# A change to a kernel

A Trainium2 kernel in Tile. Each change is traced through the code before it is run; then its result is given, and at the end why.

## The inputs

From the reference program:

~~~python
D_MODEL = 1024
BATCH = 1
SEQ = 512
DEPTH = 1
GRID_W = 64
CTX_LEN = 256
BLK = 128
WINDOW = 128
ROPE_BASE = 10000.0
EPS = 1e-6
NEG = -1e30
A_HEADS = 8
A_KV = 2
A_DH = 64
B_GROUPS = 4
B_DG = 64
B_CHUNK = 128
C_HEADS = 4
C_DQ = 32
C_DV = 64
D_MIX = A_HEADS * A_DH + B_GROUPS * B_DG + C_HEADS * C_DV
OFF_AQ = 0
OFF_AK = OFF_AQ + A_HEADS * A_DH
OFF_AV = OFF_AK + A_KV * A_DH
OFF_BU = OFF_AV + A_KV * A_DH
OFF_BV = OFF_BU + B_GROUPS * B_DG
OFF_CQ = OFF_BV + B_GROUPS * B_DG
OFF_CK = OFF_CQ + C_HEADS * 2 * C_DQ
OFF_CV = OFF_CK + C_HEADS * 2 * C_DQ
D_IN = OFF_CV + C_HEADS * C_DV
MOE_GROUPS = 4
MOE_PER_GROUP = 4
N_EXPERTS = MOE_GROUPS * MOE_PER_GROUP
MOE_TOPK = 2
D_EXPERT = 512
DEPTH_2 = 2
N_MEM = 256
HEAD_DIM = 64
SWA_HEADS = 8
SWA_KV_HEADS = 2
SWA_GROUP = SWA_HEADS // SWA_KV_HEADS
SB_HEADS = 8
SB_BLOCK = 128
HGRN_HEAD_DIM = 128
HGRN_HEADS = D_MODEL // HGRN_HEAD_DIM
HGRN_CHUNK = 32
XA_HEADS = 4
XA_HEAD_DIM = D_MODEL // XA_HEADS
CONV_WIDTH = 3
def setup_inputs(seed=0):
    out = dict(first_inputs(seed))
    for name, value in second_inputs(seed + 1).items():
        if name != "x":
            out[name + "_2"] = value
    return out
def setup_inputs(seed=0):
    import zlib
    import numpy as np
    out = dict(_drawn_inputs(seed))
    spreads = {}
    factors = {'b_ada': 3.379,
     'g_mix': 8.0,
     'sink': 8.0,
     'bs_tok': 8.0,
     'g_tok': 8.0,
     'lam_q1': 64.0,
     'lam_k1': 6.348,
     'lam_q2': 8.0,
     'lam_k2': 8.0,
     'g_sub': 8.0,
     'g_ffn': 8.0,
     'b_rg': 8.0,
     'b_re': 8.0,
     'g_final': 3.455,
     'norm_cross_2': 8.0,
     'norm_mem_2': 8.0,
     'swa_q_norm_2': 8.0,
     'swa_k_norm_2': 8.0,
     'swa_sinks_2': 33.208,
     'hgrn_o_norm_2': 19.678,
     'xa_q_norm_2': 8.0,
     'xa_k_norm_2': 8.0,
     'norm_ffn_2': 4.41,
     'ffn_conv_b_2': 4.557}
    for name, (base, spread) in spreads.items():
        noise = np.random.default_rng([zlib.crc32(name.encode()), seed]).standard_normal(out[name].shape)
        drawn = base * np.exp(spread * noise) if base else spread * noise
        out[name] = __import__('jax').numpy.asarray(drawn.astype(out[name].dtype))
    for name, factor in factors.items():
        out[name] = (out[name] * factor).astype(out[name].dtype)
    return out
~~~

## The kernel

This version passes the check below. Parts that the changes do not touch are left out, as marked.

~~~python
import itertools
import math
from contextlib import ExitStack, contextmanager
import numpy as np
import concourse.bass as bass
import concourse.tile as tile
from concourse import mybir
F32 = mybir.dt.float32
F32R = mybir.dt.float32r
BF = mybir.dt.bfloat16
I32 = mybir.dt.int32
AF = mybir.ActivationFunctionType
OP = mybir.AluOpType
AX = mybir.AxisListType
PSUM = bass.MemoryType.PSUM
DRAM = bass.MemoryType.DRAM
D = 1024
S = 512
EPS = 1e-6
NEG = -1e30
CAP = 128
NOVER = 7
# ... lines 23 to 32 stand in the diff
        while done < n:
            if self.cur is None:
                self.cur = [*self.piece(), 0]
            hi, lo, at = self.cur
            m = min(4 - at, n - done)
            yield done, m, hi[:, at:at + m], lo[:, at:at + m]
            done += m
            self.cur = None if at + m == 4 else [hi, lo, at + m]
class K:
    def __init__(self, tc, a, es):
        self.tc, self.nc, self.a = tc, tc.nc, a
        p = lambda n, b, **kw: es.enter_context(tc.tile_pool(name=n, bufs=b, **kw))
        self.cst, self.pc, self.sm = p("cst", 1), None, None
        self.stg = p("stg", 3)
        self.whl = p("whl", 3)
        self.t8 = p("t8", 13)
        self.t2 = p("t2", 8)
        self.ps = p("ps", 4, space=PSUM)
        self.pm = p("pm", 4, space=PSUM)
        self.dr = p("dr", 1, space=DRAM)
        self.aside, self.aside_in_lin = None, 0
        self.ordered, self.tail = False, None
        self.kv, self.kvd, self.memr = {}, {}, None
        self.lo_engine = self.nc.vector
        self.consts()
    SETS = {"Ln": "natural_log_exp_and_others", "Exp": "natural_log_exp_and_others", "Silu": "silu_and_others",
            "Sigmoid": "sigmoid_and_others", "Sin": "trig_and_small", "Gelu_apprx_tanh": "gelu_apprx_tanh_and_others"}
    def act(self, out, in_, func, **kw):
        tc, nc = self.tc, self.nc
        name = str(func).split(".")[-1]
        want = self.SETS.get(name)
        if want is None:
            return nc.scalar.activation(out, in_, func, **kw)
        nosync = lambda i, prev: tc.add_manual_dep(
            i, prev.name, mybir.DependencyInfo(mybir.DependencyClass.NoSync, mybir.DependencyReason.DATA),
            reason="table set")
        if want != self.set_now:
            ld = nc.scalar.preload_act_table_set(want)
            for i in self.set_users:
                nosync(ld.ins, i)
            self.set_now, self.set_load, self.set_users = want, ld.ins, []
        r = nc.scalar.activation(out, in_, func, **kw)
        nosync(r.ins, self.set_load)
        self.set_users.append(r.ins)
        return r
    def after(self, i, prev):
        self.tc.add_manual_dep(i.ins, prev.ins.name, mybir.DependencyInfo(mybir.DependencyClass.NoSync, mybir.DependencyReason.DATA),
                               reason="order")
    def mm(self, *args, **kw):
        return self.queued(self.nc.tensor.matmul(*args, **kw))
    def tr(self, *args):
        return self.queued(self.nc.tensor.transpose(*args))
    def queued(self, i):
        if self.ordered:
            if self.tail is not None:
                self.after(i, self.tail)
            self.tail = i
        else:
            self.tail = None
        return i
    @contextmanager
    def in_order(self, on=True):
        was, self.ordered = self.ordered, on
        yield
# ... lines 97 to 109 left out
    def pack(self, name, queue=None):
        n = sum(w for _, w in PACKS[name])
        t = self.pc.tile([128, n], F32, name="c_" + name, tag="pack")
        (queue or self.nc.scalar).dma_start(t, self.a[name])
        at = {}
# ... lines 115 to 117 left out
    def consts(self):
# ... lines 119 to 121 left out
        self.ones = self.cst.tile([128, 128], F32, name="ones")
        nc.gpsimd.memset(self.ones, 1.0)
# ... lines 124 to 127 left out
        for l in range(2):
            c = self.colt[:, COLMAP[f"xa_kn{l}"]:COLMAP[f"xa_kn{l}"] + 2]
            nc.vector.tensor_scalar(c, c, 1 / 16, None, op0=OP.mult)
    def col(self, name, i=0):
        at = COLMAP[name] + i
        return self.colt[:, at:at + 1]
    def bank(self, dt=F32, shape=(128, 512)):
        return self.ps.tile(list(shape), dt, name="bk", tag="bk")
    def ms(self, dt=F32, shape=(128, 512)):
        return self.pm.tile(list(shape), dt, name="ms", tag="ms")
    def big(self, shape, dt=F32, name="b8"):
        return self.t8.tile([128] + list(shape), dt, name=name, tag="b8")
    def two(self, shape=(512,), dt=F32, name="b2"):
        return self.t2.tile([128] + list(shape), dt, name=name, tag="b2")
    def step(self):
        if self.aside is not None:
            aside, self.aside = self.aside, None
            self.aside = aside if next(aside, "end") != "end" else None
# ... lines 146 to 148 left out
    def load_piece(self, ap):
        nc = self.nc
        for _ in range(self.aside_in_lin):
            self.step()
        st = self.stg.tile([128, 4, 512], F32, name="stage", tag="st")
        nc.sync.dma_start(st, ap)
        hi = self.whl.tile([128, 4, 512], F32R, name="whi", tag="whi")
        lo = self.whl.tile([128, 4, 512], F32R, name="wlo", tag="wlo")
        nc.scalar.activation(hi, st, AF.Copy)
        self.lo_engine.tensor_tensor(lo, st, hi, op=OP.subtract)
        return hi, lo
# ... lines 160 to 162 left out
    def lin(self, *args, **kw):
        for _ in self.lin_steps(*args, **kw):
            pass
    def lin_steps(self, st, ngroups, kt, lhs, evac, weights_move=False, blocks=4, n=512, extra=None, first_k=True, late=()):
        nc = self.nc
        for g in range(ngroups):
            ps = [self.bank() for _ in range(blocks)]
            for k0, cnt, whi, wlo in st.chunks(kt):
# ... lines 171 to 197 left out
    def rstd(self, ps, scale, n=512, out=None):
        nc = self.nc
        m = self.two(name="ms_")[:, :n]
        nc.vector.tensor_scalar(m, ps, scale, EPS, op0=OP.mult, op1=OP.add)
        return self.root(m, n, out)
    def root(self, m, n=512, out=None):
        nc = self.nc
        r = self.two(name="rstd")[:, :n] if out is None else out
# ... lines 206 to 208 left out
        nc.scalar.activation(q, r, AF.Square)
# ... lines 210 to 212 left out
    def norm_r(self, xs, n=512):
        nc = self.nc
        acc = self.two(name="sqa")[:, :n]
        for k in range(8):
            if k == 0:
                nc.scalar.activation(acc, xs(k), AF.Square)
            else:
                sq = self.two(name="sq")[:, :n]
                nc.scalar.activation(sq, xs(k), AF.Square)
                if k < 7:
                    nc.vector.tensor_tensor(acc, acc, sq, op=OP.add)
        ps = self.ms()[:, :n]
        self.mm(ps, self.ones, acc, start=True, stop=False)
        self.mm(ps, self.ones, sq, start=False, stop=True)
        return self.rstd(ps, 1.0 / D, n)
    def norm_parts(self, xs, gain, n, shift, r):
        nc = self.nc
        per = 2048 // n
        his, los = ([self.big([per, n], F32R, name=f"h{w}") for _ in range(8 // per)] for w in ("hi", "lo"))
        def make(ks):
            for k in ks:
# ... lines 234 to 239 left out
    def norm_late(self, gain, tokens=False, again=None):
        nc = self.nc
        his = [self.big([4, 512], F32R, name="hhi") for _ in range(2)]
        los = [self.big([4, 512], F32R, name="hlo") for _ in range(2)]
        n = 1 if again is None else 2
        acc = [self.two(name="sqa") for _ in range(n)]
        for k in range(8):
# ... lines 247 to 249 left out
            sq = self.two(name="sq") if k or n > 1 else acc[0]
            nc.scalar.activation(sq, x, AF.Square)
            for i in range(n):
                if i:
                    nc.vector.scalar_tensor_tensor(acc[i], sq, again[:, k:k + 1], acc[i] if k else sq, op0=OP.mult,
                                                   op1=OP.add if k else OP.bypass)
                elif k:
                    (nc.gpsimd if n > 1 else nc.vector).tensor_tensor(acc[0], acc[0], sq, op=OP.add)
                elif n > 1:
                    nc.gpsimd.tensor_copy(acc[0], sq)
        rs, ts = [], []
        both = self.big([2, 512], F32, name="rnorms") if n > 1 else None
        for i in range(n):
            t = self.ms()
            self.mm(t, self.ones, acc[i], start=True, stop=True)
# ... lines 265 to 270 left out
            self.rstd(t, 1.0 / D, out=r)
            if i:
                nc.vector.tensor_tensor(r, r, rs[0], op=OP.mult)
            rs.append(r)
            if tokens:
                p = self.ms()[:, :4]
                for b in range(4):
                    self.mm(p[:, b:b + 1], acc[i][:, b * 128:(b + 1) * 128], self.ones[:, 0:1], start=True, stop=True)
# ... lines 279 to 288 left out
                ts.append(v)
# ... lines 290 to 297 left out
        nc.vector.scalar_tensor_tensor(q, v, -0.5, q, op0=OP.mult, op1=OP.mult)
        nc.vector.scalar_tensor_tensor(v, q, 1.5, r, op0=OP.add, op1=OP.mult)
    def ada_start(self):
        nc = self.nc
        self.mod = self.pc.tile([128, 2, 48], F32, name="mod")
        c2 = self.colt[:, COLMAP["c2"]:COLMAP["c2"] + 16].rearrange("p (k c) -> p k c", c=2)
        self.sc = self.pc.tile([128, 8, 32], F32, name="sc")
        nc.gpsimd.memset(self.sc, 0.0)
        self.act(self.sc[:, :, 0:2], c2, AF.Silu)
    def ada(self, rounds):
        nc = self.nc
        for r in rounds:
            ps = self.ms()
            for k in range(8):
                st = self.stg.tile([128, 4, 512], F32, name="stage", tag="st")
                nc.sync.dma_start(st, self.a["w_ada"][r * 8 + k])
                for j in range(4):
                    self.mm(ps[32 * j:32 * j + 32], self.sc[:, k], st[:, j], start=k == 0, stop=k == 7)
                if k < 7:
                    yield
            row = self.two(name="modr")
            nc.vector.tensor_copy(row, ps)
            t = self.ms()
            for b in range(4):
                self.tr(t[:, b * 128:(b + 1) * 128], row[:, b * 128:(b + 1) * 128], self.ident)
            tv = t.rearrange("p (b j r) -> p j b r", b=4, j=4)
            bias = self.colt[:, COLMAP["b_ada"] + r * 16:COLMAP["b_ada"] + r * 16 + 16]
            for c in range(2 if r == 0 else 1):
                nc.vector.tensor_tensor(self.mod[:, c, r * 16:(r + 1) * 16].rearrange("p (j b) -> p j b", j=4),
                                        tv[:, :, :, c], bias.rearrange("p (j b) -> p j b", j=4), op=OP.add)
            yield
    def gains(self, name, c, chunk):
        g = self.pc.tile([128, 8], F32, name=f"gain_{name}{c}")
        at = COLMAP[name]
        self.nc.vector.scalar_tensor_tensor(g, self.mod[:, c, chunk * 8:chunk * 8 + 8], 1.0, self.colt[:, at:at + 8],
                                            op0=OP.add, op1=OP.mult)
        return g
    def rope(self, out, ps, nh, r, n, cos, sin):
        nc = self.nc
        w = 2 * r * n
        t = self.two(name="rt")[:, :nh * w]
        nc.vector.tensor_tensor(out.rearrange("p (h d) -> p h d", h=nh), ps.rearrange("p (h d) -> p h d", h=nh),
                                cos[:, None, :].to_broadcast([128, nh, w]), op=OP.mult)
        tv = t.rearrange("p (h r s d) -> p h r s d", h=nh, r=r, s=2)
        pv = ps.rearrange("p (h r s d) -> p h r s d", h=nh, r=r, s=2)
        sv = sin.rearrange("p (r s d) -> p r s d", r=r, s=2)
        for e in range(2):
            nc.vector.tensor_tensor(tv[:, :, :, e], pv[:, :, :, 1 - e],
                                    sv[:, None, :, e].to_broadcast([128, nh, r, n]), op=OP.mult)
        nc.gpsimd.tensor_tensor(out, out, t, op=OP.add)
    def flip(self, src, nb, dst, scale=1.0):
        t = self.ms()
        for i in range(nb):
            self.tr(t[:, i * 128:(i + 1) * 128], src[:, i * 128:(i + 1) * 128], self.ident)
        self.nc.scalar.activation(dst, t[:, :nb * 128].rearrange("p (i t) -> p i t", i=nb), AF.Copy, scale=scale)
    def spill_x(self):
        self.xd = self.dr.tile([128, 8, 512], F32, name="xd")
        for i in range(2):
            self.nc.scalar.dma_start(self.xd[:, 4 * i:4 * i + 4], self.xs[i])
    def load_x(self, src=None):
        src = self.xd if src is None else src
        xs = [self.big([4, 512], F32, name=f"x{i}") for i in range(2)]
        for i in range(2):
# ... lines 361 to 367 stand in the diff
        maskA = k1("maskA")
        wsT = k1("wsT").rearrange("p (g q) -> p g q", g=4)
        rows = self.rows
        row = lambda n: rows[:, ROWMAP[n][0]:ROWMAP[n][0] + ROWMAP[n][1]]
        bd64 = k1("bd64")
        identr = self.pc.tile([128, 128], F32R, name="identr")
        nc.vector.tensor_copy(identr, self.ident)
# ... lines 375 to 383 stand in the diff
            nc.vector.scalar_tensor_tensor(sc_, row(f"lam_q{i + 1}"), 1.0, row(f"lam_k{i + 1}"), op0=OP.mult, op1=OP.mult,
                                           accum_out=lam[:, i:i + 1])
        self.act(lam[:, 0:2], lam[:, 0:2], AF.Exp)
        lam_init = 0.8 - 0.6 * math.exp(0.0)
        nc.vector.scalar_tensor_tensor(lam[:, 2:3], lam[:, 0:1], lam_init, lam[:, 1:2], op0=OP.add, op1=OP.subtract)
        gs = self.colt[:, COLMAP["g_sub"]:COLMAP["g_sub"] + 1]
        nc.vector.tensor_scalar(gs, gs, 1.0 - lam_init, None, op0=OP.mult)
        t = [self.big([2048], F32, name=n) for n in ("kva", "cvo")]
        ka, va = t[0][:, :768], t[0][:, 768:1536].rearrange("p (b d) -> p b d", b=6)
        cv = t[1][:, :1536].rearrange("p (b d) -> p b d", b=6)
# ... lines 394 to 400 stand in the diff
            if g > 1:
                return
            w = 256 if g else 512
            if k0 == 0:
                for b in range(2):
                    cps[b] = self.ms()
            for b in range(2):
                for j in range(cnt):
                    chi, clo = hc(k0 + j)
                    c = slice(b * 128, (b + 1) * 128)
                    k = k0 + j
                    self.mm(cps[b][:, :w], chi[:, c], whi[:, j, :w], start=k == 0, stop=False)
                    self.mm(cps[b][:, :w], chi[:, c], wlo[:, j, :w], start=False, stop=False)
                    self.mm(cps[b][:, :w], clo[:, c], whi[:, j, :w], start=False, stop=k == 7)
            if k0 + cnt == 8:
                for b in range(2):
                    evac_c(g, b, cps[b])
        def stack(src, dst, keys):
            for i in range(2):
                w = self.two(dt=F32R, name="cst")
                v = w.rearrange("p (m c s d) -> p m c s d" if keys else "p (m s c d) -> p m c s d", m=4, s=2, c=2)
                s = src[:, i * 128:(i + 1) * 128].rearrange("p (m d) -> p m d", m=4)[:, :, None, :].to_broadcast([128, 4, 2, 32])
                nc.scalar.activation(v[:, :, :, 0], s, AF.Copy)
                nc.vector.tensor_tensor(v[:, :, :, 1], s, v[:, :, :, 0], op=OP.subtract)
                t = self.ms(F32R)
                for m in range(4):
                    self.tr(t[:, m * 128:(m + 1) * 128], w[:, m * 128:(m + 1) * 128], identr)
                (nc.vector.tensor_copy if i else nc.scalar.copy)(dst(i), t.rearrange("p (m t) -> p m t", m=4))
        keys_at = lambda b: lambda i: ck[b // 2][:, 4 * i:4 * i + 4, (b % 2) * 128:(b % 2) * 128 + 128]
        def evac_c(g, b, ps):
            t = self.two(name="kc")
            if g == 0:
                nc.vector.tensor_copy(t[:, :128], ps[:, :128])
                flip(t, 1, ka[:, None, b * 128:(b + 1) * 128])
                nc.scalar.activation(va[:, b], ps[:, 128:256], AF.Copy)
                nc.scalar.activation(cv[:, b], ps[:, 256:512], AF.Copy)
            else:
                nc.vector.tensor_copy(t[:, :256], ps[:, :256])
                stack(t[:, :256], keys_at(b), True)
        def evac(g, b, ps):
            tok = slice(b * 128, (b + 1) * 128)
            if g == 0:
                t = self.two(name="kr")[:, :128]
                self.rope(t, ps[:, :128], 2, 2, 16, cosA[:, b], sinA[:, b])
                flip(t, 1, ka[:, None, 256 + b * 128:256 + (b + 1) * 128])
                nc.scalar.activation(va[:, 2 + b], ps[:, 128:256], AF.Copy)
                nc.scalar.activation(cv[:, 2 + b], ps[:, 256:512], AF.Copy)
            elif g == 1:
                t = self.two(name="cr")
                self.rope(t, ps, 16, 2, 8, cosC[:, b], sinC[:, b])
                stack(t[:, :256], keys_at(2 + b), True)
                stack(t[:, 256:], lambda i: cq[i][:, :, tok], False)
            elif g == 2:
                t = self.two(name="qr")
                self.rope(t, ps, 8, 2, 16, cosA[:, b], sinA[:, b])
                flip(t, 4, self.qa[:, :, tok], scale=0.125)
            else:
                self.act(self.uv[:, :, b], ps.rearrange("p (s d) -> p s d", s=2), AF.Gelu_apprx_tanh)
        self.aside, self.aside_in_lin = self.ada((1,)), 2
        lin = self.lin_steps(st, 4, 8, hx, evac, weights_move=True, extra=extra, late=(3,))
        for i, _ in enumerate(itertools.islice(lin, 18)):
            if i == 10:
                st.ahead = 1
# ... lines 464 to 467 left out
        def map_(n, h):
            p = ps_[n, h] = self.whl.tile([128, 2, 768], F32, name="cp", tag="wlo" if h % 2 else "whi")
            b = [self.ms() for _ in range(3)]
# ... lines 471 to 561 left out
        def gated():
# ... lines 563 to 570 left out
            for i in range(2):
                sq = self.two(name="vsq").rearrange("p (a d) -> p a d", a=8)
                nc.scalar.activation(sq, vg[:, 8 * i:8 * i + 8], AF.Square)
                nc.vector.tensor_reduce(var[:, 8 * i:8 * i + 8], sq, axis=AX.X, op=OP.add)
# ... lines 575 to 579 left out
            for gp in range(2):
                t = self.ms()
                for i in range(2):
# ... lines 583 to 585 left out
                    nc.vector.scalar_tensor_tensor(u[:, :, d], t[:, i * 256:(i + 1) * 256].rearrange("p (n d) -> p n d", n=4),
                                                   self.col("bs_tok", g), u[:, :, d], op0=OP.add, op1=OP.mult)
# ... lines 588 to 594 left out
        def maps_out():
            for f in range(2):
                sq = self.two(name="osq")
                nc.scalar.activation(sq, oc[f], AF.Square)
                t = self.ms()
                self.mm(t, bd64, sq, start=True, stop=True)
                r = self.rstd(t, 1 / 64)
# ... lines 602 to 618 left out
        for _ in range(4):
            self.step()
        map_(*todo[0])
        for i, (n, h) in enumerate(todo):
# ... lines 623 to 627 left out
            if i in (13,):
                next(win)
# ... lines 630 to 643 left out
        self.aside = self.ada((2,))
        for i, _ in enumerate(win):
            if i == 1:
                maps_out()
            next(side, None)
            self.step()
        for _ in side:
            pass
# ... lines 652 to 660 left out
        self.lin(Stream(self, self.a["w_out"]), 2, 8, yparts, add_gated)
# ... lines 662 to 674 left out
    def moe(self):
# ... lines 676 to 701 left out
        def steps(n):
            for _ in itertools.islice(aside, n):
                pass
# ... lines 705 to 708 left out
        hf = [self.big([4, 512], F32, name="h2f") for _ in range(2)]
# ... lines 710 to 770 left out
        self.mm(pp, trib, mb, start=True, stop=False)
# ... lines 772 to 808 left out
        slot = self.pc.tile([128, 2, 4], I32, name="slot")
# ... lines 810 to 865 left out
        def static(e):
            def job():
                if e % 4 == 0 and e:
                    lists(e // 4)
                return Stream(self, self.a["w_moe"][e]), idx[:, e:e + 1], moed[e * CAP:e * CAP + 128, :]
            return job
        def overflow(j, ei, ix):
            er = nc.values_load(ei[0:1, 0:1], engines=[mybir.EngineType.SP], min_val=0, max_val=15)
            w = self.a["w_moe"][bass.ds(er, 1)].rearrange("o n p a c -> (o n) p a c")
            return Stream(self, w), ix[:, 0:1], moed[bass.ds(j * CAP + 16 * CAP, CAP), :]
# ... lines 876 to 886 left out
        for b in range(4):
# ... lines 888 to 893 left out
            ys.append(rr)
# ... lines 895 to 899 left out
    def experts(self, jobs, h2d):
# ... lines 901 to 917 left out
        def prod(st, o, n, hi, lo):
            for k0, cnt, whi, wlo in st.chunks(n):
# ... lines 920 to 932 left out
        def down(e):
            st, _, out = todo[e]
# ... lines 935 to 940 left out
            for c in range(2):
                o = self.bank()
                prod(st, o, 4, lambda k: hh[:, k * 128:(k + 1) * 128], lambda k: hl[:, k * 128:(k + 1) * 128])
# ... lines 944 to 957 left out
    def rope_tables(self, k3):
# ... lines 959 to 986 left out
        for i in range(2):
# ... lines 988 to 994 left out
            tabs.append((tc_, ts_))
        return tabs
    def swa_sb(self):
# ... lines 998 to 1004 left out
        at, fin = COLMAP["norm_mix0"], COLMAP["g_final"]
# ... lines 1006 to 1018 left out
        def heads(ps, nh, b, tab, scale):
            sq = self.two(name="hsq")[:, :nh * 64]
            nc.scalar.activation(sq, ps, AF.Square)
            v = self.sm.tile([128, nh], F32, name=f"hv{nh}")
            nc.vector.tensor_reduce(v, sq.rearrange("p (h d) -> p h d", h=nh), axis=AX.X, op=OP.add)
# ... lines 1024 to 1031 left out
        def evac(g, b, ps):
            tok = slice(b * 128, (b + 1) * 128)
            if g == 0:
                raw = self.two(name="hraw")
                nc.scalar.copy(raw, ps)
                self.flip(heads(raw, 8, b, tabs[0], 0.125), 4, qa[:, :, tok])
# ... lines 1038 to 1041 left out
        st = Stream(self, self.a["w_abin"])
        self.lin(st, 2, 8, parts, evac, weights_move=True)
# ... lines 1044 to 1048 left out
        for k in range(8):
            nc.vector.scalar_tensor_tensor(self.x(k), self.x(k), self.col("g_final", k), r1, op0=OP.mult, op1=OP.mult)
        self.spill_x()
        def values():
            ps = [self.bank() for _ in range(4)]
            for s0, cnt, whi, wlo in st.chunks(4):
# ... lines 1055 to 1067 left out
        self.aside = itertools.chain(values(), self.lin_steps(st, 2, 8, parts, evac_f, first_k=False))
# ... lines 1069 to 1073 left out
        def window(n):
            o = self.ms()
            w = 256 if n else 128
            for g in range(2):
                r64 = slice(g * 64, g * 64 + 64)
                pp = []
                for hp in range(2):
# ... lines 1081 to 1100 left out
                    pp.append(p)
# ... lines 1102 to 1113 left out
        def sticks(hb):
            A, C = [], []
            mm = lambda o, l, r, s, e: self.mm(o, l, r, start=s, stop=e, skip_group_check=True)
            def scores(o, h, kb, first):
                r64 = slice(h * 64, h * 64 + 64)
                return mm(o, kb_[r64, hb, kb * 128:(kb + 1) * 128], qb[r64, hb, kb * 128:], first, False)
            def second(o, h, kb, prev):
                self.after(scores(o, h, kb, False), prev)
            def fails(z, diag, e=None):
# ... lines 1123 to 1126 left out
                self.act(e, e, AF.Ln, bias=self.ones[:, 0:1])
# ... lines 1128 to 1141 left out
            for h in range(2):
                z = self.ms()
                second(z[:, 384:], h, 3, scores(z[:, :384], h, 1, True))
                A.append((z, fails(z, dA)))
# ... lines 1146 to 1148 left out
            for h in range(2):
                z = self.bank()
                scores(z, h, 0, True)
                C.append((z, fails(z, dC)))
            rest = []
# ... lines 1154 to 1181 left out
        self.lin(Stream(self, self.a["w_about"]), 2, 8,
                 lambda k: (ya[0][:, k], ya[1][:, k]) if k < 4 else (yb[0][:, k - 4], yb[1][:, k - 4]), self.add_x)
    def hgrn(self):
# ... lines 1185 to 1204 left out
        for i in range(2):
            t = self.pc.tile([128, 4, 128], F32, name=f"st{i}")
            nc.gpsimd.memset(t, 0.0)
            sts.append(t)
        parts, (rn,), rt = self.norm_late(lambda k: self.col("norm_mix1", k), tokens=True)
        self.spill_x()
        st = Stream(self, self.a["w_hin"])
        y = [self.big([4, 512], F32, name=f"hy{i}") for i in range(2)]
        def project(qt, res):
# ... lines 1214 to 1231 left out
            yield from self.lin_steps(st, 1, 8, parts, evac, first_k=qt == 0, late=(0,))
        def project_vg(v, gt):
            ps = [self.bank() for _ in range(4)]
            for k0, cnt, whi, wlo in st.chunks(8):
# ... lines 1236 to 1262 left out
        def chain(qt, P, kk, q, sf, v, gt):
            banks = [[self.ms() for _ in range(2)] for _ in range(2)]
# ... lines 1265 to 1276 left out
            for l in range(7):
# ... lines 1278 to 1280 left out
                X = [self.two(name=f"hx") for _ in range(2)]
                Pv, Sv, qv, kv = vw(P), vw(sf), vw(q), vw(kk)
                nb = 512 // B
                for h in range(2):
# ... lines 1285 to 1287 left out
                    nc.gpsimd.tensor_tensor(xw[:, :, 0], kv[:, hm, 0], Sv[:, hm, 0], op=OP.mult)
# ... lines 1289 to 1309 left out
            for h in range(2):
# ... lines 1311 to 1352 left out
                sq = self.two(name="hosq")
                nc.scalar.activation(sq, o, AF.Square)
                t = self.ms()
                self.mm(t, self.ones, sq, start=True, stop=True)
                nc.vector.scalar_tensor_tensor(y[hh // 4][:, hh % 4], o, self.col("o_norm"), gt[:, h], op0=OP.mult, op1=OP.mult)
                m = both[:, h]
                nc.vector.tensor_scalar(m, t, 1 / 128, EPS, op0=OP.mult, op1=OP.add)
                means.append(m)
# ... lines 1361 to 1363 left out
                w = y[qt // 2][:, (qt * 2 + h) % 4]
                nc.vector.tensor_tensor(w, w, self.root(means[h]), op=OP.mult)
        res = {}
        for _ in project(0, res):
            pass
        yp = []
        def parts_of(qt):
            for k in (2 * qt, 2 * qt + 1):
                self.split(yp[k // 4][0][:, k % 4], yp[k // 4][1][:, k % 4], y[k // 4][:, k % 4])
        def out_steps():
            for i in range(2):
                yp.append([self.big([4, 512], F32R, name=f"hyp{i}{j}") for j in range(2)])
            for qt in range(3):
                parts_of(qt)
            yield from self.lin_steps(Stream(self, self.a["w_hout"]), 2, 8,
                                      lambda k: (yp[k // 4][0][:, k % 4], yp[k // 4][1][:, k % 4]), self.add_x)
        for qt in range(3):
            self.aside = itertools.chain(project_vg(*res[qt][4:]), project(qt + 1, res))
            means = chain(qt, *res[qt])
            self.finish()
            finish(qt, means)
        self.load_x()
        out = out_steps()
        self.aside = itertools.chain(project_vg(*res[3][4:]), itertools.islice(out, 6))
        finish(3, chain(3, *res[3]))
        self.finish()
        parts_of(3)
        for _ in out:
            pass
    def mem_parts(self, l):
        nc = self.nc
        mt = self.big([8, 256], F32, name="mem")
        nc.sync.dma_start(mt, self.a["memT"])
        hi, lo = self.big([8, 256], F32R, name="mhi"), self.big([8, 256], F32R, name="mlo")
        for k in range(8):
            g = self.col(f"norm_mem{l}", k)
            nc.scalar.activation(hi[:, k], mt[:, k], AF.Copy, scale=g)
            nc.vector.scalar_tensor_tensor(lo[:, k], mt[:, k], g, hi[:, k], op0=OP.mult, op1=OP.subtract)
        return lambda k: (hi[:, k], lo[:, k]), mt
    def mem_factor(self, mt):
        nc = self.nc
        self.memr = self.cst.tile([128, 256], F32, name="memr")
        self.memt = self.cst.tile([128, 2], F32, name="memt")
        acc = self.two(name="sqa")[:, :256]
        for k in range(8):
            sq = self.two(name="sq")[:, :256] if k else acc
            nc.scalar.activation(sq, mt[:, k], AF.Square)
            if k:
                nc.gpsimd.tensor_tensor(acc, acc, sq, op=OP.add)
        ps = self.ms()
        self.mm(ps[:, :256], self.ones, acc, start=True, stop=True)
        for b in range(2):
            self.mm(ps[:, 256 + b:257 + b], acc[:, b * 128:(b + 1) * 128], self.ones[:, 0:1], start=True, stop=True)
        self.rstd(ps[:, :256], 1.0 / D, 256, out=self.memr)
        nc.vector.tensor_scalar(self.memt, ps[:, 256:258], 1.0 / D, EPS, op0=OP.mult, op1=OP.add)
        self.small_rstd(self.memt, 2)
    def mem_kv(self, *args):
        for _ in self.mem_kv_steps(*args):
            pass
    def mem_kv_steps(self, l, parts, half):
        nc = self.nc
        if l not in self.kvd:
            self.kvd[l] = self.dr.tile([2, 128, 2048], F32, name=f"kvd{l}")
        raw, sqs = {}, {}
        out = None
        def ev_k(g, m, ps):
            raw[m] = w = self.two(name="kraw")[:, :256]
            nc.vector.tensor_tensor(w, ps[:, :256], self.memr, op=OP.mult)
# ... lines 1432 to 1445 stand in the diff
        if half == 0:
            out = self.big([8, 256], F32, name=f"kh{l}")
            yield from self.lin_steps(st, 2, 8, parts, ev_k, n=256)
        else:
            out = self.big([2, 1024], F32, name=f"vv{l}")
            yield from self.lin_steps(st, 2, 8, parts, ev_v, weights_move=True, blocks=2)
        nc.scalar.dma_start(self.kvd[l][half], out.rearrange("p a b -> p (a b)"))
    def load_kv(self, l):
        kh = self.big([8, 256], F32, name=f"kh{l}")
        vv = self.big([2, 1024], F32, name=f"vv{l}")
        self.nc.scalar.dma_start(kh.rearrange("p a b -> p (a b)"), self.kvd[l][0])
        self.nc.scalar.dma_start(vv.rearrange("p a b -> p (a b)"), self.kvd[l][1])
        self.kv[l] = (kh, vv)
    def cross(self, l):
        nc = self.nc
        kh, vv = self.kv[l]
        parts, (rn,), _ = self.norm_late(lambda k: self.col(f"norm_cross{l}", k))
        q = [self.big([4, 512], F32, name="xq") for _ in range(2)]
        sqs = {}
        def ev_q(g, m, ps):
            (nc.vector.tensor_copy if m % 2 else nc.scalar.copy)(q[g][:, m], ps)
            sq = sqs[m] = self.two(name="qsq")
            nc.scalar.activation(sq, q[g][:, m], AF.Square)
            if m % 2:
                nc.gpsimd.tensor_tensor(sq, sq, sqs[m - 1], op=OP.add)
                t = self.ms()
                self.mm(t, self.ones, sq, start=True, stop=True)
                v = self.two(name="qv")
                nc.vector.tensor_tensor(v, t, rn, op=OP.mult)
                nc.vector.tensor_tensor(v, v, rn, op=OP.mult)
                r = self.rstd(v, 1.0 / 256)
                nc.vector.tensor_tensor(r, r, rn, op=OP.mult)
                for b in range(2):
                    w = q[g][:, m - 1 + b]
                    nc.vector.scalar_tensor_tensor(w, w, self.col(f"xa_qn{l}", b), r, op0=OP.mult, op1=OP.mult)
        ohi, olo = [], []
        def head(h):
            if h % 2 == 0:
                ohi.append(self.big([4, 512], F32R, name="ohi"))
                olo.append(self.big([4, 512], F32R, name="olo"))
            qh = lambda b: q[h // 2][:, (h % 2) * 2 + b]
            m = self.sm.tile([128, 4], F32, name="xm")
            p = [self.two(name="xp").rearrange("p (n k) -> p n k", n=2) for _ in range(2)]
            den = self.sm.tile([128, 4], F32, name="xden")
            for n2 in range(2):
                s = self.ms()
                for n in (2 * n2, 2 * n2 + 1):
                    for b in range(2):
                        self.mm(s[:, (n % 2) * 256:(n % 2 + 1) * 256], qh(b)[:, n * 128:(n + 1) * 128],
                                         kh[:, h * 2 + b], start=b == 0, stop=b == 1)
                nc.vector.tensor_reduce(m[:, 2 * n2:2 * n2 + 2], s.rearrange("p (n k) -> p n k", n=2), axis=AX.X,
                                        op=OP.max, negate=True)
                for n in (2 * n2, 2 * n2 + 1):
                    self.act(p[n2][:, n % 2], s[:, (n % 2) * 256:(n % 2 + 1) * 256], AF.Exp, bias=m[:, n:n + 1],
                             accum_out=den[:, n:n + 1])
            yield
            nc.vector.reciprocal(den, den)
            for n in range(4):
                pn = p[n // 2][:, n % 2]
                nc.vector.tensor_scalar(pn, pn, den[:, n:n + 1], None, op0=OP.mult)
            pt = []
            for b in range(2):
                t = self.ms()
# ... lines 1509 to 1512 left out
                pt.append(w)
# ... lines 1514 to 1522 left out
        def heads(h):
            for _ in itertools.zip_longest(head(h), head(h + 1)):
                self.step()
        qs = self.lin_steps(Stream(self, self.a[f"w_xq{l}"]), 2, 8, parts, ev_q)
        for _ in itertools.islice(qs, 9):
            pass
        self.aside = qs
        heads(0)
        self.finish()
        out = self.lin_steps(Stream(self, self.a[f"w_xo{l}"]), 2, 8,
                             lambda k: (ohi[k // 4][:, k % 4], olo[k // 4][:, k % 4]), self.add_x)
        self.aside = itertools.islice(out, 4)
        heads(2)
        self.finish()
        for _ in out:
            pass
    def add_x(self, g, m, ps):
        x = self.x(g * 4 + m)
        self.nc.vector.tensor_tensor(x, x, ps, op=OP.add)
    def ffn(self, l):
        nc = self.nc
        parts, (rn,), _ = self.norm_late(lambda k: self.col(f"norm_ffn{l}", k))
        up = Stream(self, self.a[f"w_up{l}"])
        down = Stream(self, self.a[f"w_dn{l}"])
        for g0, g1 in ((0, 6), (6, 11)):
            act = {}
            us = {}
            def ev(g, m, ps, g0=g0):
                G = g0 + g
                f = G * 2 + (m % 2) + (22 if m >= 2 else 0)
                u, w = self.two(name="u"), self.sm.tile([128, 512], F32, name="uw")
                nc.vector.tensor_tensor(w, ps, rn, op=OP.mult)
                nc.scalar.activation(u, w, AF.Identity, bias=self.col(f"conv_b{l}", f),
                                     scale=self.col(f"conv_w2{l}", f))
                nc.vector.scalar_tensor_tensor(u[:, 1:], w[:, :511], self.col(f"conv_w1{l}", f), u[:, 1:],
                                               op0=OP.mult, op1=OP.add)
                nc.vector.scalar_tensor_tensor(u[:, 2:], w[:, :510], self.col(f"conv_w0{l}", f), u[:, 2:],
                                               op0=OP.mult, op1=OP.add)
                if m < 2:
                    self.act(u, u, AF.Silu)
                    us[m] = u
                else:
                    if m == 2:
                        act[G] = self.big([2, 2, 512], F32R, name="act")
                    nc.gpsimd.tensor_tensor(u, u, us[m - 2], op=OP.mult)
                    self.split(act[G][:, m - 2, 0], act[G][:, m - 2, 1], u)
            self.lin(up, g1 - g0, 8, parts, ev, first_k=g0 == 0)
            self.lin(down, 2, 2 * (g1 - g0),
                     lambda k, g0=g0: (act[g0 + k // 2][:, k % 2, 0], act[g0 + k // 2][:, k % 2, 1]), self.add_x)
def build(tc, a):
    with ExitStack() as es:
        k = K(tc, a, es)
        with k.phase("mix"):
            mem, mt = k.mem_parts(0)
            k.ada_start()
            ada = k.ada((0,))
            kv = k.mem_kv_steps(0, mem, 0)
            for i in range(4):
                next(kv)
                for _ in range(2):
                    next(ada, None)
                if i == 1:
                    k.load_x(a["xT"])
                elif i == 2:
# ... lines 1587 to 1605 stand in the diff
            k.swa_sb()
        with k.phase("cross"):
            k.load_kv(0)
            k.cross(0)
        with k.phase("ffn0"):
            k.ffn(0)
        with k.phase("hgrn"):
            k.hgrn()
        with k.phase("cross1"):
            k.load_kv(1)
            k.cross(1)
        with k.phase("ffn1"):
            k.ffn(1)
        for i in range(2):
            tc.nc.sync.dma_start(a["out"][:, 4 * i:4 * i + 4], k.xs[i])
COLMAP = {}
def _colbuild():
    at = 0
    for name, n in COLS:
        COLMAP[name] = at
        at += n
    return at
COLS = [("c2", 16), ("b_ada", 48), ("g_mix", 8), ("g_ffn", 8), ("g_sub", 1), ("bs_tok", 4), ("g_final", 8), ("o_norm", 1)]
PACKS = {"k1": [("cosA", 256), ("sinA", 256), ("cosC", 128), ("sinC", 128), ("maskA", 384), ("wsT", 512), ("bd64", 128)],
         "k2": [("w_r", 160), ("triS", 128), ("iota", 128), ("misc", 172)],
         "k3": [("inv", 32), ("swa", 128), ("maskS", 256), ("triS", 128), ("ntri", 128), ("none", 128)],
         "k4": [("maskH", 192), ("lb", 16)]}
MISC = {"prio": 0, "tok": 4, "base": 12, "kval": 76}
ROWMAP, NROW = {}, 0
for _n, _w in (("lam_q1", 32), ("lam_k1", 32), ("lam_q2", 32), ("lam_k2", 32), ("sink", 8), ("g_tok", 256), ("b_r", 20)):
    ROWMAP[_n] = (NROW, _w)
    NROW += _w
for _l in range(2):
    COLS += [(f"norm_mix{_l}", 8), (f"norm_mem{_l}", 8), (f"xa_kn{_l}", 2), (f"norm_cross{_l}", 8), (f"xa_qn{_l}", 2), (f"norm_ffn{_l}", 8),
             (f"conv_b{_l}", 44), (f"conv_w0{_l}", 44), (f"conv_w1{_l}", 44), (f"conv_w2{_l}", 44)]
NCOL = _colbuild()
def slices(w, groups):
    K_ = w.shape[0]
    out = []
    for cols in groups:
        s = w[:, cols].reshape(K_ // 128, 128, 512)
        out.append(s)
    s = np.concatenate(out)
    pad = -len(s) % 4
    assert not pad
    return np.ascontiguousarray(s.reshape(-1, 4, 128, 512).transpose(0, 2, 1, 3))
def cols512(n):
    return [np.arange(i, i + 512) for i in range(0, n, 512)]
def fl(x):
    return np.ascontiguousarray(x.T.reshape(-1, 128, x.shape[0]).transpose(1, 0, 2))
def host(i):
    o, parts_ = {}, {}
    g = lambda n: np.asarray(i[n])
    o["ident"] = np.eye(128, dtype=np.float32)
    o["xT"], o["ctxT"] = fl(g("x")[0]), fl(g("ctx")[0])
    o["w_ada"] = np.ascontiguousarray(g("w_ada")[0].reshape(8, 128, 3, 4, 512).transpose(2, 0, 1, 3, 4)).reshape(24, 128, 4, 512)
    ar = np.arange
    qperm = np.concatenate([ar(64) + 64 * (gg * 4 + j) for j in range(4) for gg in range(2)])
    o["w_in"] = slices(g("w_in")[0], [np.concatenate([ar(512, 768), ar(1792, 2048)]),
                                      np.concatenate([ar(1536, 1792), ar(1280, 1536)]), qperm, ar(768, 1280)])
    o["w_out"] = slices(g("w_out")[0][np.concatenate([ar(768, 1024), ar(512, 768), qperm])], cols512(1024))
    t = ar(S)
    for nm, n in (("A", 16), ("C", 8)):
        inv = np.float32(10000.0) ** (-ar(n, dtype=np.float32) / np.float32(n))
# ... lines 1670 to 1679 left out
    parts_["bd64"] = np.kron(np.eye(2), np.ones((64, 64))).astype(np.float32)
# ... lines 1681 to 1697 left out
    for l in range(2):
        cols[f"norm_mem{l}"] = g("norm_mem_2")[l]
        cols[f"xa_kn{l}"] = g("xa_k_norm_2")[l]
# ... lines 1701 to 1706 left out
        kv = g("xa_w_kv_2")[l]
        o[f"w_xkv{l}"] = slices(kv, cols512(2048))
# ... lines 1709 to 1715 left out
        for k0, k1 in ((0, 12), (12, 22)):
            for c in range(2):
                s.append(dn[k0 * 128:k1 * 128, c * 512:(c + 1) * 512].reshape(k1 - k0, 128, 512))
# ... lines 1719 to 1756 left out
    for k_, its in PACKS.items():
# ... lines 1758 to 1760 left out
def kernel(**inputs):
# ... lines 1762 to 1773 left out
    got = r.results[0]["out_0"]
    return np.ascontiguousarray(got.transpose(2, 1, 0).reshape(1, S, D))
~~~

## The check

Each version is built for the chip and then run in the instruction-level simulator with its race detector on. The run must end, and the outputs must be finite and agree with the reference within bounds. A version can fail by a data race, a semaphore race, a deadlock, NaN or inf, wrong values, a read of memory that it has not written, or a refusal by the build. The simulator fills memory that was never written with NaN and refuses most reads of bytes that still belong to an earlier tile. Tile gives a tile its slot at its first write; tiles of one tag take their slots in the order in which the code first writes them, while other ready work may be reordered; a deadlock over slots is found when the kernel is built. The race detector takes semaphore waits and drains, with what follows from them, as order. Queue order serves between TensorE's matmuls and transposes, except in the row-tile case below; on another engine it does not order a compute instruction's write after an earlier compute instruction's read, whatever the distance. It also counts as data races, when nothing orders them, two engines on one PSUM bank and 32-partition quadrant, reads included; two matmuls from different row tiles of one tiling mode into one bank and quadrant; and two Pool instructions in which different Q7 cores both read or both write the same 16 partitions, the cores being counted from each operand's start partition. A wait on an engine's compute instruction covers its earlier compute instructions. Most reads of SBUF or PSUM bytes last written under another tensor's name are refused, padding included.

## Change 1, to the kernel above

~~~diff
--- before.py
+++ after.py
@@ -23,10 +23,12 @@
 class Stream:
     def __init__(self, k, ap, ahead=0):
         self.k, self.ap, self.i, self.ahead, self.cur, self.got = k, ap, 0, ahead, None, []
+    def fetch(self):
+        self.got.append(self.k.load_piece(self.ap[self.i]))
+        self.i += 1
     def piece(self):
         while len(self.got) <= self.ahead and self.i < self.ap.shape[0]:
-            self.got.append(self.k.load_piece(self.ap[self.i]))
-            self.i += 1
+            self.fetch()
         return self.got.pop(0)
     def chunks(self, n):
         done = 0
@@ -361,7 +363,7 @@
             self.nc.sync.dma_start(xs[i], src[:, 4 * i:4 * i + 4])
         self.xs = xs
         self.x = lambda j: xs[j // 4][:, j % 4]
-    def first(self):
+    def first(self, rest):
         nc = self.nc
         k1 = self.pack("k1", nc.sync)
         cosA, sinA, cosC, sinC = (k1(n).rearrange("p (b d) -> p b d", b=4) for n in ("cosA", "sinA", "cosC", "sinC"))
@@ -375,9 +377,14 @@
         gx, gc = self.gains("g_mix", 0, 1), self.gains("g_mix", 1, 1)
         hx, make_x = self.norm_parts(self.x, lambda k: gx[:, k:k + 1], 512, lambda k: self.mod[:, 0, k:k + 1], self.rx)
         hc, make_c = self.norm_parts(self.ct, lambda k: gc[:, k:k + 1], 256, lambda k: self.mod[:, 1, k:k + 1], self.rc)
-        for ks in (range(4), range(4, 8)):
-            make_x(ks)
-            make_c(ks)
+        st = Stream(self, self.a["w_in"])
+        st.fetch()
+        make_x(range(4))
+        make_c(range(4))
+        for _ in rest:
+            pass
+        make_x(range(4, 8))
+        make_c(range(4, 8))
         lam = self.pc.tile([128, 4], F32, name="lam")
         sc_ = self.two(name="lamt")[:, :32]
         for i in range(2):
@@ -394,7 +401,6 @@
         oc = [v[:, 1536:] for v in t]
         ck = [self.big([8, 256], F32R, name="ckT") for _ in range(3)]
         cq = [self.big([4, 512], F32R, name="cqT") for _ in range(2)]
-        st = Stream(self, self.a["w_in"])
         cps = {}
         flip = self.flip
         def extra(g, k0, cnt, whi, wlo):
@@ -1432,14 +1438,14 @@
             sq = self.two(name="ksq")[:, :256]
             nc.scalar.activation(sq, w, AF.Square)
             sqs[m] = sq
-            if m % 2:
-                q = self.ms()[:, :256]
-                self.mm(q, self.ones, sqs[m - 1], start=True, stop=False)
-                self.mm(q, self.ones, sq, start=False, stop=True)
-                r = self.rstd(q, 1.0 / 256, 256)
-                for b in range(2):
-                    nc.vector.scalar_tensor_tensor(out[:, g * 4 + m - 1 + b], raw[m - 1 + b],
-                                                   self.col(f"xa_kn{l}", b), r, op0=OP.mult, op1=OP.mult)
+            if m == 3:
+                q = self.ms()
+                for i in range(4):
+                    self.mm(q[:, (i // 2) * 256:(i // 2 + 1) * 256], self.ones, sqs[i], start=i % 2 == 0, stop=i % 2 == 1)
+                r = self.rstd(q, 1.0 / 256)
+                for i in range(4):
+                    nc.vector.scalar_tensor_tensor(out[:, g * 4 + i], raw[i], self.col(f"xa_kn{l}", i % 2),
+                                                   r[:, (i // 2) * 256:(i // 2 + 1) * 256], op0=OP.mult, op1=OP.mult)
         def ev_v(g, m, ps):
             nc.scalar.activation(out[:, m, g * 512:(g + 1) * 512], ps, AF.Copy, scale=self.memt[:, m:m + 1])
         st = Stream(self, self.a[f"w_xkv{l}"][4 * half:4 * half + 4])
@@ -1587,19 +1593,20 @@
                     ct = k.big([8, 256], F32, name="ctx")
                     tc.nc.sync.dma_start(ct, a["ctxT"])
                     k.ct = lambda j: ct[:, j]
+                if i == 3:
+                    next(ada, None)
+                    break
+                for _ in range(3 + i % 2):
+                    next(kv, None)
                 if i == 0:
                     k.mem_factor(mt)
-                for _ in range(3 + i % 2):
-                    next(kv, None)
                 if i == 1:
                     k.rx = k.norm_r(k.x)
                 elif i == 2:
                     k.rc = k.norm_r(k.ct, 256)
-            for _ in kv:
-                pass
             k.rows = k.const("rows", queue=tc.nc.sync)
             with k.phase("first"):
-                k.first()
+                k.first(kv)
             with k.phase("moe"):
                 k.moe()
         with k.phase("swa"):
~~~

### Trace

1. Hunks in order.
 - `Stream.fetch` is split out of `piece`. It touches tags `st`, `whi`, `wlo` (3 slots each).
 - `first` takes `rest`. `st` for `w_in` is made earlier and fetches one piece; the remaining kv steps run between `make_x(range(4))`/`make_c(range(4))` and the second halves. This touches tags `b8`, `b2`, `bk`, `ms`.
 - The old `st = Stream(...)` line goes.
 - `ev_k` now works once per group of four, at `m == 3`: one `ms` bank of 512 columns, four matmuls, one 512-wide `rstd`, four multiplies. It touches `b2` and `ms`.
 - `build` runs kv steps before `mem_factor`, stops kv at i = 3 after one step, and passes the rest to `first`.

2. Stream count. `fetch` appends piece 0 and sets `i` to 1. The first `piece()` finds `len(self.got) <= self.ahead` as 1 <= 0, false, and pops it. Later calls find 0 <= 0 and load. Nothing is skipped or loaded twice, and `st.ahead = 1` at i == 10 works as before. The name `st` exists before `lin_steps` uses it.

3. Does the early fetch run out of `whi`/`wlo` slots? `w_xkv` gives 4 pieces of four k each. kv steps per trip are 1+3, 1+4, 1+3, 1, a total of 14. The yields stand in omitted lines. The old counts 4, 9, 13, 18 fit nine per group, and `islice(qs, 9)` before `heads(0)` fits group 0 being finished at nine. Step 14 is then k = 4 of group 1, with the last kv piece loaded. Live are that piece and the fetched one, 2 of 3. If the last kv piece were instead loaded inside `rest`, the count is still at most 3. This closes.

4. Is `self.memr` None when `ev_k` first runs? At i = 0 four kv steps precede `mem_factor`. With the spacing above that is k = 0 to 3 of group 0, with no evacuation. Group 0 evacuates at step 9, in trip i = 1, after `mem_factor` has created `memr`. The yield lines are left out, but the printed counts agree with this.

5. ada. Eight steps, two per trip for four trips: seven yields for k < 7, and the eighth after the writes of `self.mod`. The extra `next(ada, None)` only ends the generator. `gains` reads `mod` afterwards, so it is written. This closes.

6. PSUM in `ev_k`. `q` is `[128, 512]` F32, 2 KiB, one bank. i = 0 starts columns 0:256 and i = 1 ends them; i = 2 starts columns 256:512 and i = 3 ends them. The Trainium skill's PSUM page says `first_mm` clears bits over the whole bank but no data. The first group is complete when the i = 2 matmul clears, provided that this order holds. All four write one tile in one bank, in program order on TensorE, and Tile tracks dependences by bank. The values survive. Columns 0:256 serve m = 0, 1 and columns 256:512 serve m = 2, 3; `xa_kn` index `i % 2` matches the old `b`. The arithmetic closes.

7. `b8` count in `first`, which now has kv unfinished: mhi, mlo, kh0, x0, x1, ctx, four tiles for `hx` (per = 4, two hi and two lo) and two for `hc`. That is 12 of 13. `mt` is released after `mem_factor`. After `rest`, mhi, mlo and kh0 are released by the last matmul and the DMA to `kvd`, as they were before the later tiles of the old version. This closes.

8. `b2` count, 8 slots. In group 0 (step 9, before `norm_r`), raw[0..3] and sqs[0..3] are allocated. The squares can be released by their matmuls, which need only their own squares, so the scheduler may run them once each square exists. Then come `m = self.two(name="ms_")` and `r = self.two(name="rstd")`, while all four `raw` stay live because their readers need `r`. That is 6, and 7 if root's `q` is also a `b2` tile. It fits.

9. Group 1. When does it evacuate relative to `rx` and `rc`? `k.rx = k.norm_r(k.x)` and `k.rc = k.norm_r(k.ct, 256)` return `self.rstd(ps, 1.0 / D, n)` with `out=None`, so both are `b2` tiles. Their last readers are the `make_x(range(4, 8))` and `make_c(range(4, 8))` calls, now placed after `for _ in rest`. Both are live across group 1's evacuation. Live: rx, rc, raw[0], raw[1], raw[2], raw[3] = 6. The squares pass through the two remaining slots: sq0 and sq1 go to their matmuls, then sq2 and sq3. That part does not block. Then `ms_` makes 7 and `rstd` makes 8.

10. Does `root` need one more? Its visible line is `nc.scalar.activation(q, r, AF.Square)`, with q as wide as r, here 512. The twin lines in `small_rstd` read v, q and r together: `scalar_tensor_tensor(q, v, -0.5, q...)`, then `(v, q, 1.5, r...)`. The Newton step therefore holds m, r and q at once. The line that allocates q is left out. Its neighbours take width-n tiles from `self.two`, and if q does too the demand is 2 + 4 + 3 = 9 against 8.

11. Can any of the nine be released first? raw[0..3] wait for the final `r`, hence for q. m is read after q. rx and rc wait for the second half of `make_x`/`make_c`, which come later in code. Those could run ahead only if they write no new `b2` tile, since first writes of one tag keep code order. The body of `make` is left out; a temporary is likely, because hi and lo are both derived from a scaled and shifted value. With a `b2` temporary it stands behind q in the tag, and the cycle is closed: q waits for a slot, rx waits for make, make waits behind q.

12. The same count on the version before: in group 1, rx and rc 2, raw of one pair 2, and m, r, q 3, a total of 7 of 8. It fits with q in `b2`. The batching adds two live `raw` tiles, which takes the demand over the limit by exactly one.

13. `ones`, `sq` and `raw` are written before use under their own names. Vector reading `ps` from PSUM with `memr` from SBUF is unchanged, and r's slices are SBUF. Nothing illegal is added.

14. Weighing. Streams, PSUM groups, `b8`, ada and the order of `memr` hold. The one fault is the `b2` tag: nine tiles needed at once in group 1's `rstd`, with eight slots. It rests on two omitted lines, where q and make's temporary are allocated; both point to `self.two`. If either lies elsewhere the version runs clean. A slot cycle is found when the kernel is built, ahead of any value, so the forecast is a deadlock.

Verdict before the run: it deadlocks (chance of passing: 34 in 100).

### Result

The version deadlocked.

~~~text
DeadlockException: Deadlock detected!
Tile rq_643 (needed by I-644, InstActivation from kernel.py::211) is waiting for a slot of tag 'b2' of pool 't2' (bufs=8); all of that tag's slots are held by kraw_500, kraw_597, kraw_613, kraw_629, ms__638, rstd_369, rstd_475, rstd_640.
Tile bk_925 (needed by I-947, InstMatmult from kernel.py::84) is waiting for a slot of tag 'bk' (without tag= or offset=, a tile's tag is its name) of pool 'ps' (bufs=4); all of that tag's slots are held by bk_698, bk_699, bk_700, bk_701.
Tile whi_1061 (needed by I-1063, InstActivation from kernel.py::159) is waiting for a slot of tag 'whi' (without tag= or offset=, a tile's tag is its name) of pool 'whl' (bufs=3); all of that tag's slots are held by whi_1035, whi_791, whi_943.
Tile stage_1756 (needed by I-1757, InstDMACopy from kernel.py::156) is waiting for a slot of tag 'st' of pool 'stg' (bufs=3); all of that tag's slots are held by stage_1059, stage_1352, stage_1434.
If the tiles on a line above must be live at the same time, raise bufs= for their tag or give some of them another tag.
  line 1778, in kernel: with tile.TileContext(nc) as tc:
~~~

## Trying a fix

Steps 9 to 11 found this. The `b2` line's holders are rstd_369 and rstd_475 (rx, rc), kraw_500, kraw_597, kraw_613, kraw_629, ms__638 and rstd_640; rq_643 is the ninth. Keeping the raw keys in `out` frees four slots and keeps the batching.

~~~diff
--- before.py
+++ after.py
@@ -1434,5 +1434,5 @@
         out = None
         def ev_k(g, m, ps):
-            raw[m] = w = self.two(name="kraw")[:, :256]
+            raw[m] = w = out[:, g * 4 + m]
             nc.vector.tensor_tensor(w, ps[:, :256], self.memr, op=OP.mult)
             sq = self.two(name="ksq")[:, :256]
~~~

At rq, `b2` now needs rx, rc, ms_, rstd and rq: five of eight, since the squares leave with their matmuls. `out` already exists before `ev_k` runs, and each final multiply reads and writes the same F32 slice. The new risk is that kh0 or kh1 takes its `b8` slot at m == 0 instead of m == 3; step 7 counts 12 of 13 in `first`, but the later user of `mem_kv_steps` stands in left-out lines. Another hidden slot shortage there weighs most. Chance of passing: 82 in 100.

The patched version passed the check.

The run confirms that moving the four raw keys into `out` cures the fault for the check and keeps the batching; the patched version was not run on a chip. It adds no wait beyond data order and undoes no line of the change. It gives up a little `b8` room: kh0 and kh1 hold their slots from m == 0. The pass does not prove the count of five at rq, nor the guess about the left-out later user.

## Why change 1 failed

Eight slots of `b2` are filled in first-write order, and a slot comes free only after its tile's last read or write. That rule comes from the code, the stated check and the message.

The readers of rx and rc come later in code and are likely held behind the Newton temporary by that order, but the body of `make` is not printed. The `bk`, `whi` and `st` lines are likely backlog.

Before the change, finishing each pair at `if m % 2:` kept the count at 2 + 2 + 3 = 7.

On a chip. The build stops while the instructions are being ordered, so no program exists and nothing reaches a chip.

The trace in hindsight. The forecast was right. Steps 9, 10 and 12 decided it, and the message's eight holders and one waiter bear out the count of nine. Step 3's "Step 14 is then k = 4 of group 1" is likely false: `kraw_500` falls between `rstd_475` and `kraw_597`, so group 1's m = 0 was likely already evacuated by the single kv step at i = 3, before `first`. The count does not change. Step 4's conclusion on `memr` stands. The reading of step 14 rests on left-out yields. Step 10 guessed the tag of q, and the message settles it as `b2`. Step 11's temporary inside `make` remains a guess. The patched version passed without a change to `make` or to the place of `rest`, so taking the raw tiles out of `b2` was enough.

To carry over. When per-pair work is batched into a larger group, recount the tag's live tiles at the deepest helper temporary, including long-lived results that callers still hold in the same tag.
